# A change to a kernel

A Trainium2 kernel in Tile. Each change is traced through the code before it is run; then its result is given, and at the end why.

## The inputs

From the reference program:

~~~python
D_MODEL = 1024
BATCH = 1
SEQ = 256
DEPTH = 2
N_HEADS = 16
HEAD_DIM = 64
N_KV_HEADS = 4
ROT_DIM = HEAD_DIM // 4
ROPE_THETA = 500000.0
MOBA_BLOCK = 256
MOBA_TOPK = 3
MOBA_QCHUNK = 32
WINDOW = 128
D_FF = 2816
CONV_W = 3
N_A = DEPTH // 2
N_B = DEPTH - N_A
EPS = 1e-6
NEG = -1e30
DEPTH_2 = 1
CHUNK = 64
A_HEADS = 8
A_DK = 128
A_DV = 256
CONV_W_2 = 4
B_HEADS = 4
B_DK = 256
B_DV = 512
ROPE_BASE = 10000.0
D_FF_2 = 4 * D_MODEL
A_QK = A_HEADS * A_DK
A_V = A_HEADS * A_DV
B_QK = B_HEADS * B_DK
B_V = B_HEADS * B_DV
IN_SIZES = (A_QK, A_QK, A_V, A_V, A_HEADS, A_HEADS, B_QK, B_QK, B_V, B_V, D_MODEL, D_MODEL)
D_IN = sum(IN_SIZES)
_drawn_inputs = setup_inputs
def setup_inputs(seed=0):
    out = dict(first_inputs(seed))
    for name, value in second_inputs(seed + 1).items():
        if name != "x":
            out[name + "_2"] = value
    return out
def setup_inputs(seed=0):
    import zlib
    import numpy as np
    out = dict(_drawn_inputs(seed))
    spreads = {}
    factors = {'attn_norm': 8.0, 'kv_norm': 8.0, 'sinks_b': 46.691, 'ffn_norm': 2.977, 'conv_b': 5.948}
    for name, (base, spread) in spreads.items():
        noise = np.random.default_rng([zlib.crc32(name.encode()), seed]).standard_normal(out[name].shape)
        drawn = base * np.exp(spread * noise) if base else spread * noise
        out[name] = __import__('jax').numpy.asarray(drawn.astype(out[name].dtype))
    for name, factor in factors.items():
        out[name] = (out[name] * factor).astype(out[name].dtype)
    return out
~~~

## The kernel

This version passes the check below. Parts that the changes do not touch are left out, as marked.

~~~python
from contextlib import ExitStack
import numpy as np
import concourse.bass as bass
import concourse.tile as tile
from concourse import mybir
from concourse._compat import with_exitstack
F32 = mybir.dt.float32
F32R = mybir.dt.float32r
BF = mybir.dt.bfloat16
I32 = mybir.dt.int32
U8 = mybir.dt.uint8
AF = mybir.ActivationFunctionType
OP = mybir.AluOpType
def pause(n):
    for _ in range(n):
        yield
T = 256
D = 1024
EPS = 1e-6
LEVELS = 5
LA = 3
# ... lines 22 to 37 stand in the diff
       ("invf", 1), ("sgn", 1)]
CST = [("ident", 128), ("le", 128), ("gt", 128), ("decw", 4 * 256), ("cosb", 256), ("sinb", 256)]
def offsets(spec):
    out, o = {}, 0
    for n, w in spec:
        out[n] = (o, o + w)
        o += w
    return out, o
PRM_O, PRM_N = offsets(PRM)
CST_O, CST_N = offsets(CST)
PRM_A = PRM_O["cw0"][0]
CST_A = CST_O["decw"][0]
@with_exitstack
def body(ctx: ExitStack, tc: tile.TileContext, a):
    nc = tc.nc
    V, S, PE, G = nc.vector, nc.scalar, nc.tensor, nc.gpsimd
    ctx.enter_context(tc.manual_schedule())
    one = ctx.enter_context(tc.tile_pool(name="one", bufs=1))
    wk = ctx.enter_context(tc.tile_pool(name="wk", bufs=2))
    ps = ctx.enter_context(tc.tile_pool(name="ps", bufs=1, space=bass.MemoryType.PSUM))
    def T1(shape, dt=F32, name=None):
        return one.tile(shape, dt, name=name)
    def TW(shape, tag, bufs=2, dt=F32):
        return wk.tile(shape, dt, name=tag, tag=tag, bufs=bufs)
    side = {"n": 0, "dbusy": False}
    taken = {"w": [], "s": [], "d": []}
    BANKS = {"w": 2, "s": 2, "d": 4}
    def PT(tag="side"):
        if tag == "side":
            age = {t: taken[t][-BANKS[t]] if len(taken[t]) >= BANKS[t] else 0 for t in "sd"}
            tag = "s" if side["dbusy"] or deferred or age["s"] <= age["d"] else "d"
# ... lines 69 to 75 stand in the diff
    prm, cst = T1([128, PRM_N], name="prm"), T1([128, CST_N], name="cst")
    lvl = T1([128, LEVELS, 32], U8, "lvl")
    def P_(n, i=None):
        lo, hi = PRM_O[n]
        return prm[:, lo:hi] if i is None else prm[:, lo + i:lo + i + 1]
# ... lines 81 to 93 stand in the diff
    V.memset(mhalf, -0.5)
    half = T1([128, 2], name="half")
    V.memset(half, 0.5)
    EPS2 = T1([128, 2], name="EPS2")
    V.memset(EPS2, EPS)
    def bc(ap, n):
        return ap[:, None, :].to_broadcast([ap.shape[0], n, ap.shape[1]])
    def v2(t):
        return t.rearrange("p (a b) -> p a b", a=2)
    def mm(out, lhsT, rhs, start, stop):
        PE.matmul(out, lhsT, rhs, start=start, stop=stop, skip_group_check=True)
    def cp(eng, out, in_, scale=None):
        if eng == "S":
            S.activation(out, in_, AF.Copy, scale=scale) if scale is not None else S.copy(out, in_)
        elif scale is None:
            V.tensor_copy(out, in_)
        else:
            V.tensor_scalar(out, in_, scale, None, op0=OP.mult)
    def tr(out, in_):
        PE.transpose(out, in_, ident)
    chunks, pieces, halves = [], [], []
# ... lines 115 to 119 left out
    class Chunk:
        def __init__(self, src, cols, npieces, mm, pre=None, post=None):
            self.src, self.cols, self.np, self.mm = src, cols, npieces, mm
            self.pre, self.post = pre, post or {}
            self.bank = None
            self.g = min(2, npieces)
    def add(ck):
        ck.i = len(chunks)
        chunks.append(ck)
        return ck
    def order():
        for ck in chunks:
# ... lines 132 to 135 left out
        for i, (ck, s) in enumerate(pieces):
            last_of[where[ck.i, s]] = i
    def emit_dma(n):
        ck, s = halves[n]
# ... lines 140 to 142 left out
        nc.sync.dma_start(raws[n][:, :w], ck.src[:, c:c + w])
    def emit_hi(n):
        ck, s = halves[n]
        w = ck.cols // ck.np * ck.g
        hi = TW([128, 1024], "hi", LA + 1, F32R)
        S.activation(hi[:, :w], raws[n][:, :w], AF.Copy)
        parts[n] = [hi, w]
    def emit_lo(n, c):
        hi, w = parts[n][:2]
        if c == 0:
            parts[n].append(TW([128, 1024], "lo", LA + 1, F32R))
        lo = parts[n][2]
        c = slice(c, min(c + 512, w))
# ... lines 156 to 161 left out
    def load_w():
        emit_dma(state["dma"])
        state["dma"] += 1
    def ahead(i):
        while state["dma"] < len(halves) and state["dma"] < state["lo"] + RAW:
            load_w()
        done = False
        if state["lo"] < state["hi"]:
            state["part"] = emit_lo(state["lo"], state["part"])
            done = True
# ... lines 172 to 174 left out
        if state["hi"] < len(halves) and (state["hi"] < LA + 1 or last_of[state["hi"] - LA - 1] < i):
            emit_hi(state["hi"])
            state["hi"] += 1
            done = True
        return done
    def weights(i, ck, s):
# ... lines 181 to 183 left out
        hi, lo = parts[n][0], parts[n][-1]
        w = ck.cols // ck.np
        c = slice(s % ck.g * w, s % ck.g * w + w)
# ... lines 187 to 190 left out
    def start(gen):
        active.append(gen)
        return gen
    def step(gen):
        running.append(gen)
        try:
            next(gen)
        except StopIteration:
            active.remove(gen)
        running.pop()
    def others():
        for g in list(active):
            if g in active and g not in running:
                step(g)
    def drain(gen):
        while gen in active:
            step(gen)
# ... lines 208 to 216 left out
    zn = [0]
    def free(*tags):
        for t in tags:
            used[t] -= 1
    def wbank(more=0):
        if len(deferred) >= 4:
            drain(cur["stat"])
            late(1)
        wn[0] += 1
        if len(deferred) + more >= 2 and wn[0] % 4 in (3, 0):
            return PT("d")
        return PT("w")
    wn = [0]
    def waiting():
        return cur["stat"] in active or cur.get("kv") in active
    def late(n=99):
        while deferred and n:
            deferred.pop(0)()
            n -= 1
    def wpost(post):
        def f(bank):
            if waiting():
                deferred.append(lambda: post(bank))
            else:
                late()
                post(bank)
        return f
# ... lines 244 to 246 left out
    def products(todo, xl_last=False):
        for j in (0, 2, 1) if xl_last else (0, 1, 2):
            for o, a0, a1, b0, b1, first, last in todo:
                mm(o, *((a0, b0), (a0, b1), (a1, b0))[j], first and j == 0, last and j == 2)
    def W_chunk(src, xs, post, pre=None, bank=None):
        def m(ck, s, hi, lo):
            xh, xl = xs
            if s == 0:
                ck.bank = PT(bank) if bank else wbank()
            todo = []
            for kk in range(2):
                k = 2 * s + kk
                for f in range(2):
                    c = slice(kk * 256 + f * 128, kk * 256 + f * 128 + 128)
                    todo.append((ck.bank[:, f * T:(f + 1) * T], hi[:, c], lo[:, c], xh[:, k], xl[:, k], k == 0 and f == 0, k == 7))
            products(todo, s == 0 and 0)
        return add(Chunk(src, 2048, 4, m, pre, {3: lambda ck: wpost(post)(ck.bank)}))
    def X_chunk(src, xs, post, pre=None):
        def m(ck, s, hi, lo):
            xh, xl = xs
            if s == 0:
                ck.bank = wbank()
            todo = []
            for kk in range(2):
                k = 2 * s + kk
                for t in range(2):
                    c = slice(kk * T, kk * T + T)
                    tt = slice(t * 128, t * 128 + 128)
                    todo.append((ck.bank[:, t * T:(t + 1) * T], xh[:, k, tt], xl[:, k, tt], hi[:, c], lo[:, c], k == 0 and t == 0, k == 7))
            products(todo, True)
        return add(Chunk(src, 2048, 4, m, pre, {3: lambda ck: wpost(post)(ck.bank)}))
    def N_chunk(src, xs, n, post):
        def m(ck, s, hi, lo):
            xh, xl = xs
            ck.bank = PT("d")
            o = ck.bank[:n, :T]
            for k in range(8):
                c = slice(k * n, k * n + n)
                mm(o, hi[:, c], xh[:, k], k == 0, False)
                mm(o, hi[:, c], xl[:, k], False, False)
                mm(o, lo[:, c], xh[:, k], False, k == 7)
        return add(Chunk(src, 8 * n, 1, m, None, {0: lambda ck: wpost(post)(ck.bank)}))
    class DGroup:
        pass
    def D_chunk(grp, src, c, n, ops, post=None, pre=None, done=None):
        def m(ck, s, hi, lo):
            if c == 0:
                if s == 0:
                    grp.banks = [None] * 4
                    side["dbusy"] = True
                grp.banks[s] = PT("d")
            todo = []
            for kk in range(2):
                for f in range(2):
                    w = slice(kk * 256 + f * 128, kk * 256 + f * 128 + 128)
                    todo.append((grp.banks[s][:, f * T:(f + 1) * T], hi[:, w], lo[:, w], *ops(2 * c + kk),
                                 c == 0 and kk == 0 and f == 0, c == n - 1 and kk == 1))
            products(todo)
        p = {}
        def dpost(s):
            if s == 3:
                side["dbusy"] = False
            post(s, grp.banks[s])
# ... lines 310 to 312 left out
        elif done is not None:
            p[3] = lambda ck: done(c)
        return add(Chunk(src, 2048, 4, m, pre, p))
    def D_tail(grp, src, n, ops, post, pre=None):
        for j in range(2):
            def m(ck, s, hi, lo, j=j):
                bank = grp.banks[2 * j + s // 2]
                todo = []
                for kk in range(2):
                    for f in range(2):
                        w = slice(kk * 256 + f * 128, kk * 256 + f * 128 + 128)
                        todo.append((bank[:, f * T:(f + 1) * T], hi[:, w], lo[:, w],
                                     *ops(2 * (n - 2) + 2 * (s % 2) + kk), False, s % 2 == 1 and kk == 1))
                products(todo)
            def dpost(b):
                if b == 3:
                    side["dbusy"] = False
                post(b, grp.banks[b])
            add(Chunk(src[j], 2048, 4, m, pre if j == 0 else None,
                      {1: lambda ck, j=j: dpost(2 * j), 3: lambda ck, j=j: dpost(2 * j + 1)}))
    def W_pair(src, xs, posts):
        xh, xl = xs
        banks = []
        def mk(j):
            def m(ck, s, hi, lo):
                k = 4 * j + s
                if k == 0:
                    banks.extend([wbank(), wbank(1)])
                todo = []
                for g in range(2):
                    for f in range(2):
                        c = slice(g * 256 + f * 128, g * 256 + f * 128 + 128)
                        todo.append((banks[g][:, f * T:(f + 1) * T], hi[:, c], lo[:, c], xh[:, k], xl[:, k],
                                     k == 0 and f == 0, k == 7))
                products(todo, k == 0)
            return m
        def done(ck):
            for g in range(2):
                wpost(posts[g])(banks[g])
        add(Chunk(src[0], 2048, 4, mk(0)))
        add(Chunk(src[1], 2048, 4, mk(1), None, {3: done}))
    def X_pair(src, xs, posts):
        xh, xl = xs
        banks = []
        def mk(j):
            def m(ck, s, hi, lo):
                k = 4 * j + s
                if k == 0:
                    banks.extend([wbank(), wbank(1)])
                todo = []
                for t in range(2):
                    tt = slice(t * 128, t * 128 + 128)
                    todo.append((banks[t], xh[:, k, tt], xl[:, k, tt], hi, lo, k == 0, k == 7))
                products(todo, True)
            return m
        def done(ck):
            for t in range(2):
# ... lines 370 to 375 stand in the diff
        S.activation(hi, xT[:, k], AF.Copy, scale=g)
        V.scalar_tensor_tensor(lo, xT[:, k], g, hi.bitcast(F32), op0=OP.mult, op1=OP.subtract)
    def split(src, hi, lo):
        S.activation(hi, src, AF.Copy)
        yield
        V.tensor_tensor(lo, src, hi.bitcast(F32), op=OP.subtract)
    class Norm:
        def __init__(self, tag="nacc"):
            self.acc, self.tag = None, tag
        def room(self, b):
            if b == 0:
                self.acc = TW([128, 512], self.tag, RING.get(self.tag, 1))
                return self.acc
            return TW([128, 512], "sq")
        def feed(self, b, sq):
            if b in (1, 2):
                V.tensor_tensor(self.acc, self.acc, sq, op=OP.add)
            if b == 2:
                V.tensor_tensor(self.acc[:, :T], self.acc[:, :T], self.acc[:, T:], op=OP.add)
            self.sq = sq
        def sums(self, out):
            sum_ch(out, [self.acc[:, :T], self.sq[:, :T], self.sq[:, T:]])
    def sum_ch(out, parts):
        for t in range(2):
            for j in range(0, 128, 32):
                for i, x in enumerate(parts):
                    c = t * 128 + j
                    mm(out[j:j + 32, t:t + 1], x[:, c:c + 32], ones, i == 0, i == len(parts) - 1)
    def square(src, sq=None):
        if sq is None:
            sq = TW([128, 512], "sq")
        S.activation(sq, src, AF.Square)
        return sq
    def rows(tok, n, bank):
        for t in range(n):
            tr(bank[:, t * 128:t * 128 + 128], tok[:, t:t + 1].to_broadcast([128, 128]))
    RB = T1([128, T], name="RB")
    RTOK = T1([128, 2], name="RTOK")
    def renorm():
# ... lines 415 to 418 left out
        for k in range(0, 8, 2):
            yield from pause(N_RN[k // 2])
            xn[k] = hold([128, 2, T], "qn")
            V.tensor_tensor(xn[k], TG[:, k:k + 2], bc(RB, 2), op=OP.mult)
            S.activation(XH[:, k:k + 2], xn[k], AF.Copy)
# ... lines 424 to 426 left out
    def stat(norm):
        ni[0] += 1
        n = ni[0]
        yield from pause(N_SY[n])
        p = PT("s")
        norm.sums(p)
        m = TW([128, 2], "tok2", 4)
        V.tensor_scalar(m, p[:, :2], 1.0 / D, EPS, op0=OP.mult, op1=OP.add)
        G.tensor_tensor(RTOK, m, mhalf[:, :2], op=OP.pow)
        yield from pause(N_STAT[n])
        p = PT("s")
        rows(RTOK, 2, p)
        S.copy(RB, p[:, :T])
    cur = {}
    ni = [0]
    CT, ST = T1([128, T], name="CT"), T1([128, T], name="ST")
    CR, SR = T1([128, T], name="CR"), T1([128, T], name="SR")
    def angles():
        posi, kq, pf, ang = SR.bitcast(I32), CR, CT, ST
        yield from pause(4)
# ... lines 447 to 451 left out
        V.tensor_scalar(ang, pf, P_("invf"), None, op0=OP.mult)
        yield from pause(4)
        V.tensor_scalar(kq, ang, float(np.float32(0.15915494309189535)), MAGIC, op0=OP.mult, op1=OP.add)
        V.tensor_scalar(kq, kq, MAGIC, None, op0=OP.subtract)
        yield from pause(4)
# ... lines 457 to 461 left out
        yield from pause(3)
        S.activation(CT, pf, AF.Sin)
        S.activation(ST, ang, AF.Sin)
        yield from pause(3)
        V.tensor_scalar(ST, ST, P_("sgn"), None, op0=OP.mult)
        masks2()
    def rope_rows():
        V.tensor_tensor(CR, CT, RB, op=OP.mult)
        V.tensor_tensor(SR, ST, RB, op=OP.mult)
    def rope(bank, out, C, S_):
        sw, t1 = TW([128, 512], "u"), TW([128, 512], "y")
        V.stream_shuffle(sw, bank, mask=SWAP)
        V.tensor_tensor(v2(t1), v2(bank), bc(C, 2), op=OP.mult)
        V.tensor_tensor(v2(sw), v2(sw), bc(S_, 2), op=OP.mult)
        V.tensor_tensor(out, v2(t1), v2(sw), op=OP.add)
    MF, MW = T1([128, 256], BF, "MF"), T1([128, 256], BF, "MW")
    identb = T1([128, 128], BF, "identb")
# ... lines 479 to 493 left out
    def attend(q, k, v, slot, window=False, sink=None, delay=0, done=False):
        yield from pause(delay + 1)
# ... lines 496 to 498 left out
        e = [TW([128, 384], "h", HB) for _ in range(2)]
        qbs = ((0, slice(0, 128), MW[:, 128:256]), (1, slice(128, 384), MW if window else MF))
        for h in range(2):
            r = slice(64 * h, 64 * h + 64)
            b = PT()
            mm(b[:, 0:128], q[r, 0:128], k[r, 0:128], True, False)
            mm(b[:, 128:384], q[r, 128:256], k[r, 0:256], True, False)
            for qb, c, m in qbs:
                i = 2 * h + qb
                V.tensor_tensor_reduce(e[h][:, c], b[:, c], m, 0.125, -3e38 if sink is None else P_("sinks", sink + h),
                                       op0=OP.add, op1=OP.max, accum_out=mx[:, i:i + 1])
        if done:
            free("qk")
        V.tensor_scalar(nm, mx, -1.0, None, op0=OP.mult)
        for h in range(2):
            for qb, c, _ in qbs:
                i = 2 * h + qb
                S.activation(e[h][:, c], e[h][:, c], AF.Exp, bias=nm[:, i:i + 1], accum_out=sums[:, i:i + 1])
        if sink is not None:
            es = TW([128, 4], "es", 4)
            for h in range(2):
                S.activation(es[:, 2 * h:2 * h + 2], nm[:, 2 * h:2 * h + 2], AF.Exp,
                             bias=P_("sinks", sink + h))
        yield from pause(2)
# ... lines 523 to 526 left out
        for h in range(2):
            for qb, c in ((0, slice(0, 128)), (1, slice(128, 384))):
                i = 2 * h + qb
                cp("V", e[h][:, c], e[h][:, c], ri[:, i:i + 1])
        yield from pause(1)
        pT = [TW([128, 384], "h", HB) for _ in range(2)]
        for h in range(2):
            b = PT()
            for i in range(3):
                tr(b[:, i * 128:i * 128 + 128], e[h][:, i * 128:i * 128 + 128])
            cp("S", pT[h], b[:, :384])
        yield from pause(1)
        b = PT()
        for h in range(2):
            o = slice(64 * h, 64 * h + 64)
            mm(b[o, 0:256], v(0, h), pT[h][:, 0:256], True, False)
            mm(b[o, 128:256], v(1, h), pT[h][:, 256:384], False, True)
        o = TW([128, T], "e")
        cp("S", o, b[:, :T])
        yield from split(o, *slots(slot))
    VA = REG[:, 0:2048].rearrange("p (t c) -> p t c", t=2)
    xs0 = (XH, XL)
# ... lines 549 to 573 stand in the diff
    def feed(b, *p, **kw):
        fed[b] = start(feed_x(b, *p, **kw))
        step(fed[b])
# ... lines 577 to 590 stand in the diff
            if j == 0:
                drain(cur["ang"])
                rope_rows()
            qk = hold([128, 2, T], "qk")
            rope(bank, qk, CR, SR)
            att[j] = start(attend(qk[:, 0], qk[:, 1],
# ... lines 597 to 607 stand in the diff
        if s == 3:
            start_stat(norm)
    def o_post(norm, gain):
        return lambda s, bank: resid(norm, s, bank, gain)
    def need(*js):
        def f():
            for j in js:
                while j not in att:
                    others()
                drain(att[j])
# ... lines 618 to 622 left out
    D_tail(g0, a["wo0t"], 4, slots, o_post(nf0, "g_ffn0"), need(4, 5, 6, 7))
    def evac(u, bank, raw):
        if raw:
            V.tensor_tensor(u, v2(bank), bc(RB, 2), op=OP.mult)
        else:
            cp("S", u, v2(bank))
    def tables():
        lvli = REG[:, 0:LEVELS * 32].bitcast(I32)
        nc.scalar.dma_start(lvli, a["lvl"])
        nc.scalar.dma_start(cst[:, CST_A:], a["cst"][:, CST_A:])
        def cast():
            yield from pause(40)
            V.tensor_copy(lvl.rearrange("p a b -> p (a b)"), lvli)
        start(cast())
    def ffn(l, dpost):
        cw, cb = "cw%d" % l, "cb%d" % l
        tasks = {}
        def act(j, bank):
# ... lines 641 to 643 left out
            for i in range(2):
                t = j + 22 * i
                S.activation(y[:, i], u[:, i], AF.Identity, bias=P_(cb, t), scale=P_(cw, 3 * t + 2))
            yield from pause(2)
            for s in (1, 2):
                for i in range(2):
                    V.scalar_tensor_tensor(y[:, i, s:], u[:, i, :T - s], P_(cw, 3 * (j + 22 * i) + 2 - s),
# ... lines 651 to 653 left out
            yield from pause(2)
# ... lines 655 to 657 left out
        def post(j):
            def f(bank):
                tasks[j] = start(act(j, bank))
                step(tasks[j])
            return f
        def pre(c):
            def f():
                drain(tasks[2 * c])
                drain(tasks[2 * c + 1])
# ... lines 667 to 670 left out
        W_pair(a["wu%dp" % l], xsR, [post(0), post(1)])
        if l == 0:
            chunks[-2].pre = tables
        for j in range(2, 22):
            W_chunk(a["wu%d" % l][j - 2], xsR, post(j))
# ... lines 676 to 682 left out
    def ffn0_post(s, bank):
        def second():
            yield from ()
            for k in range(8):
                split_gain(k, P_("g_kv", k), XH[:, k], XL[:, k])
        resid(n1, s, bank, "g_attn1")
        if s == 3:
            cur["kv"] = start(second())
    ffn(0, ffn0_post)
    KB, VB = [REG[:, 2048 + 512 * i:2560 + 512 * i].rearrange("p (a t) -> p a t", a=2) for i in range(2)]
    def k1_post(bank):
        rope(bank, KB, CR, SR)
    def v1_post(bank):
        for t in range(2):
            cp("V", VB[:, t], bank[:, t * T:t * T + T], RTOK[:, t:t + 1])
    def q1_task(c, bank):
        q = hold([128, 2, T], "qk")
        rope(bank, q, CR, SR)
# ... lines 701 to 709 left out
    def q1_post(c):
        def f(bank):
            if c == 0:
                rope_rows()
            step(start(q1_task(c, bank)))
        return f
    def kv1_post(bank):
        k1_post(bank)
        kready.append(1)
    W_pair(a["wq1p"], xsR, [q1_post(c) for c in range(2)])
    W_chunk(a["wk1"][0], xs0, kv1_post)
    X_chunk(a["wv1"][0], xs0, v1_post)
    for c in range(2, 4):
        W_chunk(a["wq1"][c - 2], xsR, q1_post(c))
# ... lines 724 to 727 left out
    D_tail(g1, a["wo1t"], 4, slots, o_post(nf1, "g_ffn1"), need(4, 5, 6, 7))
    GF = T1([128, 8], name="GF")
    na, nb = Norm(), Norm("y")
    RB1 = CR
    RT2 = T1([128, 4], name="RT2")
    RT1, RTM = RT2[:, 0:2], RT2[:, 2:4]
    def stat2():
        yield from pause(5)
        p = PT("s")
# ... lines 737 to 743 left out
        yield from pause(2)
        p = PT("s")
# ... lines 746 to 749 left out
        cur["renorm"] = start(renorm())
    def resid2(s, bank):
        if s == 0:
            V.tensor_tensor(GF, P_("g_fin"), P_("g_mixpre"), op=OP.mult)
        V.tensor_tensor(xT[:, 2 * s:2 * s + 2], xT[:, 2 * s:2 * s + 2], v2(bank), op=OP.add)
        feed(s, GF, xsR, na, nb, P_("g_fin"))
        if s == 3:
            cur["stat"] = start(stat2())
# ... lines 758 to 765 left out
            V.scalar_tensor_tensor(xT[:, k], xT[:, k], P_("g_fin", k), RB1, op0=OP.mult, op1=OP.mult)
# ... lines 767 to 785 left out
        V.tensor_scalar(e1, e1, 1.0, None, op0=OP.add)
# ... lines 787 to 790 left out
        V.tensor_scalar(u1, ax, 1.0, None, op0=OP.add)
        S.activation(sp, u1, AF.Ln)
        t1 = TW([128, 2, 8], "t1", 1)
        V.tensor_scalar(t1, u1, 1.0, None, op0=OP.subtract)
        V.tensor_tensor(ax, ax, t1, op=OP.subtract)
        V.reciprocal(t1, u1)
        V.tensor_tensor(ax, ax, t1, op=OP.mult)
        V.tensor_tensor(sp, sp, ax, op=OP.add)
        V.tensor_scalar(z, z, 0.0, None, op0=OP.max)
        V.tensor_tensor(sp, sp, z, op=OP.add)
        V.tensor_tensor(sp, sp, bc(ea, 2), op=OP.mult)
# ... lines 802 to 863 left out
    def delta_task(h, bank):
# ... lines 865 to 868 left out
        sq = TW([128, 512], "sq")[:, :T]
# ... lines 870 to 982 left out
        sq = square(p)
# ... lines 984 to 1002 left out
    def z_post(h):
        def f(bank):
            drain(cur["dec"])
            z = hold([128, 2, T], "zg")
            S.activation(z, v2(bank), AF.Silu)
            sz[h] = z
        return f
    def qka_post(h):
        def f(bank):
            delta[h] = start(delta_task(h, bank))
            step(delta[h])
        return f
    def va_post(h):
        def f(bank):
            step(start(v_task(h, bank)))
# ... lines 1018 to 1020 left out
        def f(bank):
            for c in range(2):
                if t == 0:
                    vbt[0, c] = hold([128, 2, 256], "v")
                cp("S", vbt[0, c][:, t], bank[:, c * 256:c * 256 + 256], RTM[:, t:t + 1])
# ... lines 1026 to 1038 left out
        def f(bank):
            if pre:
                pre()
            S.activation(dst[:, 2 * c:2 * c + 2], v2(bank), AF.Sigmoid)
# ... lines 1043 to 1045 left out
    def rotary(bank, out):
        A, B = TW([128, 2, T], "u"), TW([128, 2, T], "y")
# ... lines 1048 to 1081 left out
        V.tensor_tensor(sqs[0], sqs[0], sqs[1], op=OP.add)
# ... lines 1083 to 1101 left out
        def f(bank):
            o = hold([128, 2, T], "qn")
            rotary(bank, o)
            qkr[h, i] = o
            if h == 3 and i == 0:
                cur["x1"] = start(x1_task())
            if i == 1:
                ret[h] = start(ret_task(h))
        return f
    def vb_post(h, c):
        def f(bank):
            v = hold([128, 2, 256], "v")
            for t in range(2):
                cp("V", v[:, t], bank[:, t * T:t * T + T])
            vbt[h, c] = v
        return f
    def gb_post(h, c):
        def f(bank):
            z = hold([128, 2, T], "zg")
            S.activation(z, v2(bank), AF.Silu)
            szb.setdefault(h, []).append(z)
# ... lines 1123 to 1130 left out
    def da_chunk():
        c = da[0]
        da[0] += 1
        def pre():
            for h in (range(8) if c == 0 else (c,)):
                drain(delta[h])
        D_chunk(ga_, a["wbra"][c], c, 8, slots, da_post, pre, da_done)
    for h in range(4):
# ... lines 1139 to 1150 left out
        if h == 0:
            for c in range(4):
                W_chunk(a["wga"][c], xs0,
                        gate_post(GA, c, (lambda: [drain(delta[i]) for i in range(8)]) if c == 0 else None))
# ... lines 1155 to 1164 left out
    for c in range(8):
        D_chunk(gb_, a["wbrb"][c], c, 8, slots, db_post, (lambda h: lambda: drain(ret[h]))(c // 2))
# ... lines 1167 to 1173 left out
    def mix_post(s, bank):
        sq = square(bank, nmix.room(s))
        for i in range(2):
            cp("S", YG[:, 2 * s + i], bank[:, i * T:i * T + T], P_("g_mixpost", 2 * s + i))
        nmix.feed(s, sq)
        ygg[s] = hold([128, 2, 256], "v")
        for i in range(2):
            cp("V", ygg[s][:, i], YG[:, 2 * s + i], P_("g_mlppre", 2 * s + i))
        if s == 3:
            mix_fin()
    def x1g_task():
        for k in range(8):
            yield
            cp("S", X1G[:, k], xT[:, k], P_("g_mlppre", k))
    xtok, ytok = {}, {}
    def to_tok(src, s, banks):
        for t in range(2):
            for i in range(2):
                c = (2 * s + i) % 4 * 128
                tr(banks[t][:, c:c + 128], src[:, 2 * s + i, t * 128:t * 128 + 128])
    def x_tok(h):
        banks = [PT("s") for _ in range(2)]
        to_tok(xT, 2 * h, banks)
        to_tok(xT, 2 * h + 1, banks)
        for t in range(2):
            xtok[t, h] = hold([128, 2, T], "zg").rearrange("p a b -> p (a b)")
            cp("S", xtok[t, h], banks[t])
    def y_tok(h):
        banks = [PT("d") for _ in range(2)]
        to_tok(YG, 2 * h, banks)
        to_tok(YG, 2 * h + 1, banks)
        for t in range(2):
            ytok[t, h] = banks[t]
    def mix_fin():
        drain(cur["x1g"])
        side["dbusy"] = True
        y_tok(0)
        p = PT("s")
# ... lines 1212 to 1216 left out
        p = PT("s")
# ... lines 1218 to 1225 left out
        for k, n in ((0, 1), (1, 1), (2, 2), (4, 2), (6, 2)):
# ... lines 1227 to 1229 left out
            S.activation(XH[:, k:k + n], y, AF.Copy)
# ... lines 1231 to 1234 left out
        cur["res"] = start(res_task())
    GR = REG[:, 2048:3072]
    YO = REG[:, 0:2048].rearrange("p (t c) -> p t c", t=2)
    def res_task():
        yield from pause(3)
        nc.sync.dma_start(GR, a["gout"])
        sums = TW([128, 2, 2], "sums", 4)
        for h in range(2):
            for t in range(2):
                V.scalar_tensor_tensor(xtok[t, h], ytok[t, h], RM[:, t:t + 1], xtok[t, h], op0=OP.mult, op1=OP.add)
                S.activation(TW([128, 512], "sq"), xtok[t, h], AF.Square, accum_out=sums[:, h, t:t + 1])
        side["dbusy"] = False
        yield from pause(3)
        V.tensor_tensor(E1, sums[:, 0], sums[:, 1], op=OP.add)
        V.tensor_scalar(E1, E1, 1.0 / D, EPS, op0=OP.mult, op1=OP.add)
        V.scalar_tensor_tensor(E1, E1, EPS, E1, op0=OP.mult, op1=OP.mult)
    gw = DGroup()
    def wout_pre(c):
        def f():
            drain(mixes[c])
            if c == 0:
                drain(cur["x1"])
                cur["x1g"] = start(x1g_task())
            x_tok(c)
# ... lines 1259 to 1261 left out
    D_tail(gw, a["woutt"], 4, xslots, mix_post, lambda: [drain(mixes[c]) for c in (2, 3)])
    mtask = {}
    def m_act(j, bank):
# ... lines 1265 to 1268 left out
        s = slice((2 * j) % 16, (2 * j) % 16 + 2)
        yield from split(t, OH[:, s], OL[:, s])
    def m_post(j):
        def f(bank):
            mtask[j] = start(m_act(j, bank))
            step(mtask[j])
        return f
    yb = {}
    ysum = T1([128, 2, 2], name="ysum")
    tail = []
    def y_mm(k, h, ts, hi, lo):
        xh, xl = slots(k)
        todo = []
        for t in ts:
            tt = slice(t * 128, t * 128 + 128)
            todo.append((yb[t, h], xh[:, tt], xl[:, tt], hi, lo, k == 0, k == 31))
        products(todo, True)
    def y_post(t, h):
        S.activation(TW([128, 512], "sq"), yb[t, h], AF.Square, accum_out=ysum[:, t, h:h + 1])
        c = slice(512 * h, 512 * h + 512)
# ... lines 1289 to 1293 left out
        if h:
            for g in range(2):
                c = slice(512 * g, 512 * g + 512)
                n = 2 if t and g else 1
                for j in range(n):
                    cc = slice(c.start + j * 512 // n, c.start + (j + 1) * 512 // n)
                    V.scalar_tensor_tensor(YO[:, t, cc], YO[:, t, cc], tail_r[:, t:t + 1], xtok[t, g][:, cc.start - c.start:cc.stop - c.start], op0=OP.mult, op1=OP.add)
                    (nc.scalar if (g + j) % 2 else nc.sync).dma_start(a["out"][t, :, cc], YO[:, t, cc])
    tail_m, tail_r = T1([128, 2], name="tail_m"), T1([128, 2], name="tail_r")
    def m_down(c):
        def m(ck, s, hi, lo):
            k, h = 2 * c + s // 2, s % 2
            if k == 0:
                side["dbusy"] = True
                for t in range(2):
                    yb[t, h] = PT("d")
            if c < 14:
                y_mm(k, h, (0, 1), hi, lo)
                return
            y_mm(k, h, (0,), hi, lo)
            tail.append((k, h, hi, lo))
        def post(ck):
            drain(cur["res"])
            for h in range(2):
                y_post(0, h)
            for h in range(2):
                for k, g, hi, lo in tail:
                    if g == h:
                        y_mm(k, h, (1,), hi, lo)
                y_post(1, h)
        add(Chunk(a["wd2"][c], 2048, 4, m, lambda: [drain(mtask[c]), c or drain(cur["res"])], {3: post} if c == 15 else None))
    W_pair(a["wu2p"], xs0, [m_post(0), m_post(1)])
    for j in range(2, 16):
        W_chunk(a["wu2"][j - 2], xs0, m_post(j), None, "s" if j == 2 else None)
# ... lines 1328 to 1357 stand in the diff
        if s == 0 and ck.pre:
            ck.pre()
        hi, lo = weights(i, ck, s)
        ck.mm(ck, s, hi, lo)
        others()
        if s in ck.post:
            ck.post[s](ck)
        if deferred and not waiting():
            late()
# ... lines 1367 to 1370 left out
def pack(inp):
    f = np.float32
    def A(n):
        return np.asarray(inp[n])
    def wc(w, cols):
        return w[:, cols].reshape(8, 128, len(cols)).transpose(1, 0, 2).reshape(128, -1)
    def wset(w, collist):
        return np.ascontiguousarray(np.stack([wc(w, c) for c in collist]))
    def dset(w):
        n = w.shape[0] // 256
        return np.ascontiguousarray(
            w.reshape(n, 2, 128, 4, 256).transpose(0, 2, 3, 1, 4).reshape(n, 128, 2048))
    def pair(w, cols):
        return np.ascontiguousarray(w[:, cols].reshape(2, 4, 128, 512).transpose(0, 2, 1, 3).reshape(2, 128, 2048))
    def wsetp(name, w, collist):
        out[name + "p"] = pair(w, np.concatenate(collist[:2]))
        out[name] = wset(w, collist[2:])
    def dsett(name, w):
        out[name] = dset(w[:-512])
        out[name + "t"] = np.ascontiguousarray(
# ... lines 1391 to 1400 stand in the diff
    out["wk1"] = wset(w, [r(256)])
    out["wv1"] = wset(w, [256 + r(256)])
    hp = np.concatenate([np.concatenate([64 * h0 + r(64), 64 * h1 + r(64)]) for h0, h1 in QB_HEADS])
    w = A("w_q_b")[0]
    wsetp("wq1", w, [hp[256 * c:256 * c + 256] for c in range(4)])
    dsett("wo1", A("w_o_b")[0][hp])
    for l in range(2):
        w = A("w_up")[l]
        wsetp("wu%d" % l, w, [np.concatenate([128 * j + r(128), 2816 + 128 * j + r(128)]) for j in range(22)])
        dsett("wd%d" % l, A("w_down")[l])
    w = A("w_in_2")[0]
    q0, k0, v0, z0, b0 = 0, 1024, 2048, 4096, 6144
# ... lines 1413 to 1418 left out
    qka = [np.concatenate([q0 + 128 * h + r(128), k0 + 128 * h + r(128)]) for h in range(8)]
    va = [v0 + 256 * h + r(256) for h in range(8)]
    out["wqva"] = pair(w, np.concatenate([qka[0], va[0]]))
# ... lines 1422 to 1430 left out
    out["wbra"] = dset(A("w_br_a_2")[0])
    out["wbrb"] = dset(A("w_br_b_2")[0])
    dsett("wout", A("w_out_2")[0])
    wsetp("wu2", A("w_up_2")[0], [256 * j + r(256) for j in range(16)])
    out["wd2"] = np.ascontiguousarray(
        A("w_down_2")[0].reshape(16, 2, 128, D).transpose(0, 2, 1, 3).reshape(16, 128, 2048))
    out["gout"] = np.ascontiguousarray(np.broadcast_to(A("norm_mlp_post_2")[0][None], (128, D)))
    def vec(v):
        return v.reshape(-1, 128).T
    def row(v):
        return np.broadcast_to(v[None], (128, v.shape[0]))
    cw, cb, ca = A("conv_w"), A("conv_b"), A("conv_a_2")[0]
    d = r(128) % 64
    half = 8
    freq = (f(500000.0) ** (-(np.arange(0, 16, 2, dtype=f)) / f(16))).astype(f)
    invf = np.where(d < 16, freq[d % half], f(0)).astype(f)[:, None]
# ... lines 1447 to 1453 stand in the diff
        "cw0": cw[0].reshape(3, 44, 128).transpose(2, 1, 0).reshape(128, 132),
        "cw1": cw[1].reshape(3, 44, 128).transpose(2, 1, 0).reshape(128, 132),
        "cb0": vec(cb[0]), "cb1": vec(cb[1]),
        "conv_a": ca.reshape(4, 32, 128).transpose(2, 1, 0).reshape(128, 128),
        "norm_a": vec(A("norm_a_2")[0]), "norm_b": vec(A("norm_b_2")[0]),
        "a_log": row(A("a_log_2")[0]), "dt_bias": row(A("dt_bias_2")[0]),
        "sinks": row(sk[np.array([h for pr in QB_HEADS for h in pr])]),
        "invf": invf, "sgn": sgn,
    }
    out["prm"] = np.ascontiguousarray(np.concatenate([vals[n] for n, _ in PRM], axis=1))
# ... lines 1464 to 1467 left out
    J, I = r(256)[:, None], r(256)[None, :]
    ok = (J // 64) <= (I // 64)
    decw = []
    for h in range(4):
        m = np.where(ok, np.exp(lg[h] * np.abs(I - J)) / 16.0, 0.0).astype(f)
        decw.append(m[0:128])
    fb = (f(10000.0) ** (-(np.arange(0, 256, 2, dtype=f)) / f(256))).astype(f)
    ang = (np.arange(T, dtype=f)[None, :] * fb[:, None]).astype(f).astype(np.float64)
    cvals = {"ident": np.eye(128, dtype=f), "le": le, "gt": gt, "decw": np.concatenate(decw, axis=1),
             "cosb": np.cos(ang).astype(f), "sinb": np.sin(ang).astype(f)}
    out["cst"] = np.ascontiguousarray(np.concatenate([cvals[n] for n, _ in CST], axis=1))
# ... lines 1479 to 1481 left out
    for l in range(LEVELS):
        s = 1 << l
        m = ((i[:, None] // (2 * s)) == (j[None, :] // (2 * s))) & ((i[:, None] // s) % 2 == 1) & ((j[None, :] // s) % 2 == 0)
        lv[:, l] = m if l else np.concatenate([m[:32].T] * 4)
    out["lvl"] = lv.reshape(128, -1)
# ... lines 1487 to 1493 left out
def kernel(**inputs):
# ... lines 1495 to 1501 left out
    return y.reshape(1, T, D)
~~~

## The check

Each version is built for the chip and then run in the instruction-level simulator with its race detector on. The run must end, and the outputs must be finite and agree with the reference within bounds. A version can fail by a data race, a semaphore race, a deadlock, NaN or inf, wrong values, a read of memory that it has not written, or a refusal by the build. The simulator fills memory that was never written with NaN and refuses most reads of bytes that still belong to an earlier tile. Tile gives a tile its slot at its first write; tiles of one tag take their slots in the order in which the code first writes them, while other ready work may be reordered; a deadlock over slots is found when the kernel is built.

## Change 1, to the kernel above

~~~diff
--- before.py
+++ after.py
@@ -22,16 +22,17 @@
 HB = 6
 RAW = 4
 N_RN = (0, 1, 1, 5)
-N_SY = (0, 6, 4, 4, 3)
-N_STAT = (0, 3, 5, 2, 5)
+N_SY = (0, 1, 4, 4, 3)
+N_STAT = (0, 2, 5, 2, 5)
 N_AD0 = (4, 0, 0, 0, 0, 0, 0, 2)
 N_AD1 = (3, 2, 1, 3, 0, 0, 2, 0)
 N_CONV4 = (0, 1, 2, 2)
-N_M1 = (1, 1, 2, 3)
+WARM = 2
+X_FIRST = 4
 MAGIC = 12582912.0
 SWAP = list(range(8, 16)) + list(range(8)) + list(range(16, 32))
 QB_HEADS = [(p, 4 + p) for p in range(4)] + [(8 + p, 12 + p) for p in range(4)]
-PRM = [("g_attn0", 8), ("g_attn1", 8), ("g_kv", 8), ("g_ffn0", 8), ("g_ffn1", 8), ("g_fin", 8),
+PRM = [("g_attn1", 8), ("g_kv", 8), ("g_ffn0", 8), ("g_ffn1", 8), ("g_fin", 8),
        ("g_mixpre", 8), ("g_mixpost", 8), ("g_mlppre", 8),
        ("cw0", 132), ("cw1", 132), ("cb0", 44), ("cb1", 44), ("conv_a", 128),
        ("norm_a", 2), ("norm_b", 16), ("a_log", 8), ("dt_bias", 8), ("sinks", 16),
@@ -69,7 +70,8 @@
         side["n"] += 1
         taken[tag].append(side["n"])
         return ps.tile([128, 512], F32, name="ps_" + tag, tag=tag, bufs=BANKS[tag])
-    xT = T1([128, 8, T], name="xT")
+    xg = T1([128, 8 + 8 * T], name="xT")
+    xT = xg[:, 8:].rearrange("p (k t) -> p k t", k=8)
     XH, XL = T1([128, 8, T], F32R, "XH"), T1([128, 8, T], F32R, "XL")
     OH, OL = T1([128, 16, T], F32R, "OH"), T1([128, 16, T], F32R, "OL")
     REG = T1([128, 4096], name="REG")
@@ -81,13 +83,16 @@
     def C_(n):
         lo, hi = CST_O[n]
         return cst[:, lo:hi]
-    nc.scalar.dma_start(prm[:, :PRM_A], a["prm"][:, :PRM_A])
-    def load_x(b):
-        nc.sync.dma_start(xT[:, 2 * b:2 * b + 2], a["x"][:, 2 * b:2 * b + 2])
-    load_x(0)
+    def load_x(k, n):
+        c = slice(8 + k * T if k else 0, 8 + (k + n) * T)
+        nc.sync.dma_start(xg[:, c], a["x"][:, c])
+    load_x(0, 1)
     ident = C_("ident")
     ones = T1([128, 1], name="ones")
     V.memset(ones, 1.0)
+    idle = PT("s")
+    for _ in range(WARM):
+        PE.matmul(idle, ones.to_broadcast([128, 128]), ones.to_broadcast([128, 512]), start=True, stop=True, skip_group_check=True)
     warm = T1([128, 1], name="warm")
     S.copy(warm, ones)
     mhalf = T1([128, 16], name="mhalf")
@@ -370,6 +375,28 @@
                 wpost(posts[t])(banks[t])
         add(Chunk(src[0], 2048, 4, mk(0)))
         add(Chunk(src[1], 2048, 4, mk(1), None, {3: done}))
+    def X_quad(src, xs, posts):
+        xh, xl = xs
+        banks = {}
+        def mk(k0):
+            def m(ck, s, hi, lo):
+                k, g = k0 + s // 2, s % 2
+                todo = []
+                for t in range(2):
+                    if k == 0:
+                        banks[t, g] = PT("d" if g else "w")
+                    tt = slice(t * 128, t * 128 + 128)
+                    todo.append((banks[t, g], xh[:, k, tt], xl[:, k, tt], hi, lo, k == 0, k == 7))
+                products(todo, True)
+            return m
+        def done(ck):
+            drain(cur["stat"])
+            for g in range(2):
+                for t in range(2):
+                    wpost(posts[t, g])(banks[t, g])
+        first = add(Chunk(src[:, :1024], 1024, 2, mk(0)))
+        first.g = 1
+        add(Chunk(src[:, 1024:], 7168, 14, mk(1), None, {13: done}))
     def slots(t):
         return OH[:, t % 16], OL[:, t % 16]
     def split_gain(k, g, hi, lo):
@@ -549,25 +576,18 @@
     xsR = (OH[:, 8:16], OL[:, 8:16])
     TG = REG[:, 2048:4096].rearrange("p (k t) -> p k t", k=8)
     fed = {}
-    def feed_x(b, g, xs, norm, norm2=None, g2=None, first=False):
+    def feed_x(b, g, xs, norm, norm2=None, g2=None):
         s = slice(2 * b, 2 * b + 2)
         for k in (2 * b, 2 * b + 1):
-            cp("V" if first else "V", TG[:, k], xT[:, k], g[:, k:k + 1])
+            cp("V", TG[:, k], xT[:, k], g[:, k:k + 1])
         S.activation(xs[0][:, s], TG[:, s], AF.Copy)
-        if not first:
-            sq = square(xT[:, s], norm.room(b))
+        sq = square(xT[:, s], norm.room(b))
         if norm2:
             sq2 = norm2.room(b)
             for i in range(2):
                 S.activation(sq2[:, i * T:i * T + T], xT[:, 2 * b + i], AF.Square, scale=g2[:, 2 * b + i:2 * b + i + 1])
-        if first:
-            yield
-        else:
-            yield from pause(3)
+        yield from pause(3)
         V.tensor_tensor(xs[1][:, s], TG[:, s], xs[0][:, s].bitcast(F32), op=OP.subtract)
-        if first:
-            yield
-            sq = square(xT[:, s], norm.room(b))
         norm.feed(b, sq)
         if norm2:
             norm2.feed(b, sq2)
@@ -577,14 +597,21 @@
     def start_stat(norm):
         cur["stat"] = start(stat(norm))
     n0 = Norm()
-    def v0_pair(t):
-        return lambda bank: cp("S", VA[:, t, 0:512], bank, RTOK[:, t:t + 1])
-    def v0_post(c):
-        def f(bank):
-            for t in range(2):
-                S.activation(VA[:, t, c * 256:c * 256 + 256], bank[:, t * T:t * T + T], AF.Copy,
-                             scale=RTOK[:, t:t + 1])
-        return f
+    def feed_first():
+        def sq(b):
+            n0.feed(b, square(xT[:, 2 * b:2 * b + 2], n0.room(b)))
+        for k in range(X_FIRST, 8):
+            split_gain(k, xg[:, k:k + 1], xsR[0][:, k], xsR[1][:, k])
+            yield
+            if k % 2:
+                sq(k // 2 - 2)
+            yield
+        for b in range(2, 4):
+            sq(b)
+            yield
+        start_stat(n0)
+    def v0_post(t, g):
+        return lambda bank: cp("S", VA[:, t, 512 * g:512 * g + 512], bank, RTOK[:, t:t + 1])
     att = {}
     def qk0_post(j):
         def f(bank):
@@ -597,11 +624,9 @@
                                   lambda t, h: VA[:, t, j * 128 + h * 64:j * 128 + h * 64 + 64],
                                   j, delay=N_AD0[j], done=True))
         return f
-    X_pair(a["wv0p"], xsR, [v0_pair(t) for t in range(2)])
-    for c in range(2, 4):
-        X_chunk(a["wv0"][c - 2], xsR, v0_post(c))
+    X_quad(a["wv0"], xsR, {(t, g): v0_post(t, g) for t in range(2) for g in range(2)})
     for j in range(8):
-        W_chunk(a["wqk0"][j], xsR, qk0_post(j))
+        W_chunk(a["wqk0"][j], xsR, qk0_post(j), None, "d" if j == 0 else None)
     def resid(norm, s, bank, gain):
         V.tensor_tensor(xT[:, 2 * s:2 * s + 2], xT[:, 2 * s:2 * s + 2], v2(bank), op=OP.add)
         feed(s, P_(gain), xsR, norm)
@@ -1328,30 +1353,22 @@
         m_down(j - 2)
     for c in (14, 15):
         m_down(c)
-    chunks[0].g = 1
     order()
-    load_w()
-    load_w()
-    load_x(1)
-    load_w()
-    load_w()
-    load_x(2)
-    load_x(3)
-    nc.scalar.dma_start(cst[:, :CST_A], a["cst"][:, :CST_A])
-    nc.scalar.dma_start(SR.bitcast(I32), a["pos"])
-    def more(n):
-        for _ in range(n):
+    for k, n in ((1, 1), (2, 2), (4, 4)):
+        load_w()
+        if k == 1:
+            load_w()
+        load_x(k, n)
+    nc.sync.dma_start(prm[:, :PRM_A], a["prm"][:, :PRM_A])
+    nc.sync.dma_start(cst[:, :CST_A], a["cst"][:, :CST_A])
+    nc.sync.dma_start(SR.bitcast(I32), a["pos"])
+    for k in range(X_FIRST):
+        split_gain(k, xg[:, k:k + 1], xsR[0][:, k], xsR[1][:, k])
+        for _ in range(4 if k == 0 else 2):
             ahead(-1)
-    for b in range(4):
-        feed(b, P_("g_attn0"), xsR, n0, first=True)
-        more(1)
-        step(fed[b])
-        more(N_M1[b])
-        if b >= 1:
-            drain(fed[b - 1])
-    start_stat(n0)
     while ahead(-1):
         pass
+    cur["stat"] = start(feed_first())
     cur["ang"] = start(angles())
     nc.sync.dma_start(prm[:, PRM_A:], a["prm"][:, PRM_A:])
     for i, (ck, s) in enumerate(pieces):
@@ -1391,10 +1408,11 @@
             w[-512:].reshape(4, 128, 2, 2, 256).transpose(2, 1, 3, 0, 4).reshape(2, 128, 2048))
     r = np.arange
     out = {}
-    out["x"] = np.ascontiguousarray(A("x")[0].T.reshape(8, 128, T).transpose(1, 0, 2))
+    x = A("x")[0].T.reshape(8, 128, T).transpose(1, 0, 2).reshape(128, -1)
+    out["x"] = np.ascontiguousarray(np.concatenate([A("attn_norm")[0].reshape(8, 128).T, x], axis=1))
     out["pos"] = np.ascontiguousarray(np.broadcast_to(A("positions")[0].astype(np.int32)[None], (128, T)))
     w = A("w_qkv_a")[0]
-    wsetp("wv0", w, [2048 + 256 * c + r(256) for c in range(4)])
+    out["wv0"] = np.ascontiguousarray(w[:, 2048:].reshape(8, 128, 1024).transpose(1, 0, 2).reshape(128, -1))
     out["wqk0"] = wset(w, [np.concatenate([128 * j + r(128), 1024 + 128 * j + r(128)]) for j in range(8)])
     dsett("wo0", A("w_o_a")[0])
     w = A("w_kv_b")
@@ -1447,7 +1465,7 @@
     sgn = np.where(d < half, f(-1), f(1)).astype(f)[:, None]
     sk = A("sinks_b")[0]
     vals = {
-        "g_attn0": vec(A("attn_norm")[0]), "g_attn1": vec(A("attn_norm")[1]), "g_kv": vec(A("kv_norm")),
+        "g_attn1": vec(A("attn_norm")[1]), "g_kv": vec(A("kv_norm")),
         "g_ffn0": vec(A("ffn_norm")[0]), "g_ffn1": vec(A("ffn_norm")[1]), "g_fin": vec(A("final_norm")),
         "g_mixpre": vec(A("norm_mix_pre_2")[0]), "g_mixpost": vec(A("norm_mix_post_2")[0]),
         "g_mlppre": vec(A("norm_mlp_pre_2")[0]),
~~~

### Trace

1. Hunks in diff order.
 - Constants: `N_SY[1]` 6→1, `N_STAT[1]` 3→2. `N_M1` goes, `WARM` and `X_FIRST` come, and `g_attn0` leaves `PRM`.
 - `xT` becomes a view of `xg` [128, 2056].
 - `load_x(k, n)` replaces the block loads; `idle` takes an "s" bank for two matmuls.
 - `X_quad`: two "w" and two "d" banks, 16 pieces.
 - `feed_x` loses `first`; `feed_first` and `v0_post(t, g)` are added.
 - One `X_quad` replaces `X_pair` plus two `X_chunk`; `wqk0[0]` takes a "d" bank.
 - Prologue: new DMA order, `cur["stat"] = start(feed_first())`.
 - `pack`: `x` carries the gain, `wv0` is one array, `vals` drops `g_attn0`.

2. Names and space. `PRM` and `vals` both lose `g_attn0`, and the offsets are computed from `PRM`. `xg` grows by 8 floats (32 bytes), `prm` shrinks by 32. `feed_x` has no printed caller passing `first`. `wv0p` goes from `pack` and from its only printed user.

3. Are `xg` bytes loaded before they are read? `load_x(0,1)` covers columns 0..264, the gain and k=0. Then (1,1) covers 264..520, (2,2) covers 520..1032 and (4,4) covers 1032..2056. Together they cover 2056 columns with no overlap. `split_gain(k, xg[:, k:k+1], ...)` reads gain column k, and Tile orders DMA before reader. Covered.

4. `idle`: fp32 ones broadcast to [128,128] and [128,512], giving 512 fp32, one bank. `V.memset(ones, 1.0)` stands above it. `PT("s")` does not evaluate `deferred`, which is used only in the `"side"` branch. Nobody reads `idle`, so its slot needs only the matmuls to finish. This closes.

5. `X_quad` by hand. The first chunk has 1024 columns, 2 pieces of 512, `g = 1`: k=0, g=0 then 1. The second has 7168 columns, 14 pieces: s=0 gives k=1, g=0; s=7 gives k=4, g=1; s=13 gives k=7, g=1. `pack` lays `wv0` out as k*1024 + column, so piece (k, g) is columns 512g of row block k. Each of the four groups has its own bank, `start` only at k=0 and `stop` at k=7. The Trainium skill's PSUM page has `first_mm` clear only its own bank, so no partial sum is lost.

6. Is each `xsR[:, k]` written before its product? k=0..3 are split in the prologue. `feed_first` is stepped once per piece by `others()`, after `ck.mm`: split 4 after piece 0, split 5 after piece 2, split 6 after piece 4, split 7 after piece 6. k=4 is first used at piece 8, k=7 at piece 14. All are early enough.

7. Statistic for layer 0. `feed_first` takes squares 0..3 at steps 4, 8, 9, 10 and calls `start_stat(n0)` at step 11 (piece 10). `stat` with n=1 pauses 1, sums at piece 12, pauses 2, and writes `RB` at piece 14. `done` runs at piece 15, after `RTOK`. `drain(cur["stat"])` is a no-op, `waiting()` is false and all four posts are emitted there. So `wqk0[0]` in the third "d" bank and `wqk0[1]` in "w" find their predecessors' readers already written.

8. What else did the removed chunks do? They called `wbank()`, which counts `wn[0] += 1`. Earlier, `X_pair` added 2, two `X_chunk` added 2 and eight `wqk0` added 8, for 12 in all. Now `X_quad` calls `PT` directly and `wqk0[0]` passes `"d"`, so only j=1..7 count: 7. Lines 619-622 are left out; the printed `D_chunk` and `D_tail` do not call `wbank`. The phase moves from 0 to 3 mod 4. Does anything depend on the phase? `if len(deferred) + more >= 2 and wn[0] % 4 in (3, 0): return PT("d")`.

9. Run it at ffn 0. The last `D_tail` post calls `start_stat(nf0)`, n=2: `N_SY[2]=4`, `N_STAT[2]=5`, so nine yields, with `rows` and the `RB` copy at step 10. Next comes `W_pair(a["wu0p"])`, with eight pieces and thus eight steps. Its two `wbank` calls see no deferred posts: before wn=13,14, now 8,9, "w" and "w" either way. At its end `stat` is still active, so `wpost` defers both posts, and two unread "w" banks are held.

10. Then `W_chunk` j=2 starts. Before: wn=15, 15%4=3, two deferred, so "d". Now: wn=10, 10%4=2, so `PT("w")`. Tag "w" has `BANKS["w"] = 2`, and both slots hold pair outputs whose readers sit in `deferred`. The guard `len(deferred) >= 4` that drains `stat` and calls `late(1)` does not fire at two.

11. Can the slot come free? The j=2 first matmul needs pair bank 0 released. The release needs its post, which `late()` emits only once `stat` has ended. `stat` ends at step 10, after the second piece of j=2, and its `rows` transposes come behind those matmuls in PE code order. The ffn evacuation with `RB` (`V.tensor_tensor(u, v2(bank), bc(RB, 2), ...)`) needs those transposes. In code order on PE the cycle closes: matmul j=2 → post → `RB` → `rows` → matmul j=2. Only a scheduler lifting `rows` past the blocked matmul would break it. The body enters `tc.manual_schedule()`, and the pauses and the `late(1)` guard are written as if trace order stands.

12. Does it recur? The printed counts give ffn 1 wn=41,42,43 before (j=2 in "d") and 36,37,38 now: 38%4=2, "w". There `stat` n=4 pauses 3+5=8 and ends at step 9, past the pair's eight pieces. Same shape. Section two's chunk order is partly left out, so nothing is claimed there.

13. Weighing. The data path of the new prologue and `X_quad` closes in steps 3 to 7, so wrong values, races and unwritten reads look unlikely. The one open fault is the shifted `wn` phase, which asks for a third "w" bank while both are held by posts that need later PE work. The forecast is a slot deadlock found at the build, with doubt only over how far the scheduler may move `rows` ahead.

Verdict before the run: it deadlocks (chance of passing: 34 in 100).

### Result

The version deadlocked.

~~~text
DeadlockException: Deadlock detected!
Tile ps_w_1780 (needed by I-1781, InstMatmult from kernel.py::109) is waiting for a slot of tag 'w' of pool 'ps' (bufs=2); all of that tag's slots are held by ps_w_1622, ps_w_1623.
Tile raw_1874 (needed by I-1875, InstDMACopy from kernel.py::148) is waiting for a slot of tag 'raw' (without tag= or offset=, a tile's tag is its name) of pool 'wk' (bufs=4); all of that tag's slots are held by raw_1686, raw_1745, raw_1776, raw_1822.
If the tiles on a line above must be live at the same time, raise bufs= for their tag or give some of them another tag.
  line 1517, in kernel: build(nc, arrays)
  line 1510, in build: with tile.TileContext(nc) as tc:
~~~

## Trying a fix

Steps 8 to 10 found this: `ps_w_1780` is likely the `ps_w` bank of chunk j=2, and `ps_w_1622` and `ps_w_1623` the held pair. The `raw` line follows from the stall. The repair supplies one count, modulo four, before ffn 0.

~~~diff
--- before.py
+++ after.py
@@ -232,5 +232,5 @@
             return PT("d")
         return PT("w")
-    wn = [0]
+    wn = [1]
     def waiting():
         return cur["stat"] in active or cur.get("kv") in active
~~~

Seven `wqk0` calls now leave `wn[0]` at 8, congruent to the former 12. At j=2 the count is 11 and the bank comes from "d"; ffn 1 reaches 39, again "d", and later calls keep their former phase. During `wqk0` nothing is deferred, so the offset changes no bank there. The remaining risk is a second fault in the new prologue that the build hid, such as a race or a wrong value; steps 3 to 7 speak against one. Chance of passing: 85 in 100.

The patched version passed the check.

The run confirms that the deadlock is gone and nothing else stops the build or the check; the patched version was not run on a chip. The patch cures the fault: chunk j=2 gets a "d" bank, and no part of the change is given up. The run does not test the ffn 1 count separately. The offset in `wn = [1]` still depends on the number of earlier `wbank` calls, so the tag rule in `wbank` remains fragile.

## Why change 1 failed

The rule that decides is in the code: `BANKS["w"] = 2`, and a bank stays held until its reader is done. While the posts of both "w" banks wait for `stat`, whose `rows` come later in the code, the next chunk therefore needs the "d" branch of `wbank`, which even with two posts deferred opens only at some values of the running count. Before the change, twelve calls ahead of ffn 0 and the pair's two put j=2 on count 15, and 15 % 4 = 3 opened that branch.

On a chip. The build stops while the instructions are being ordered, so no program exists and nothing reaches a chip.

The trace in hindsight. Steps 8 to 11 decided it, and they hold. Step 11 left open whether the scheduler might lift `rows` ahead of the blocked matmul; the failing build shows that nothing broke the cycle.

Step 12's ffn 1 counts, 36, 37 and 38, recount correctly from the printed calls but rest on left-out chunk lines. No run shows the second deadlock that step 12 expects, since the build stopped at the first. In the patched version the counts become 37, 38 and 39, and 39 % 4 = 3 selects "d", in keeping with the pass.

To carry over. When an edit adds, removes or reroutes calls to an allocator that chooses a tag by a running count, recount that counter at every later place where all slots of a tag can be held, and check that a slot of the tag chosen can come free without work that must come after the request.
